# Three-layer token mixer with attention, convolution, retention, gating and feed-forward blocks

A Trainium2 kernel in Tile, and a series of changes to it. Each change is traced through the code, then its result is given.

The kernel runs 512 tokens of width 1024 through two layers of attention, convolution and gated feed-forward, then a third with retention and spatial gating. `w_fetch` loads each weight chunk by DMA into one of two raw slots; ScalarE writes its rounded high part, VectorE or GpSimd the remainder, into four slots of `whi` and `wlo`. `mm3` forms a product on TensorE from three matmuls into one of eight PSUM banks. `Flow` keeps an estimated clock that decides in which order the Python generators emit instructions. The framework orders the engines by tracked accesses and gives a slot again only after its tile's last accessor.

## The inputs

The reference program's inputs, by name, type and shape:

~~~text
x: float32 [1, 512, 1024]
norm_mix: float32 [2, 1024]
w_in: float32 [2, 1024, 4352]
q_norm: float32 [2, 64]
k_norm: float32 [2, 64]
sinks: float32 [2, 16]
conv_w: float32 [2, 31, 512]
conv_b: float32 [2, 512]
conv_ln_g: float32 [2, 512]
conv_ln_b: float32 [2, 512]
w_conv_out: float32 [2, 512, 1024]
w_out: float32 [2, 1024, 1024]
norm_ffn: float32 [2, 1024]
w_gate_up: float32 [2, 1024, 5632]
w_down: float32 [2, 2816, 1024]
g_pre_mix_2: float32 [1024]
w_in_2: float32 [1024, 7168]
ret_decay_logit_2: float32 [2, 4]
sgu_ln_g_2: float32 [1024]
sgu_ln_b_2: float32 [1024]
w_spatial_2: float32 [4, 128, 128]
b_spatial_2: float32 [4, 128]
w_ret_o_2: float32 [1024, 1024]
w_sgu_o_2: float32 [1024, 1024]
w_out_2: float32 [1024, 1024]
g_post_mix_2: float32 [1024]
g_pre_ffn_2: float32 [1024]
w_up_2: float32 [1024, 5632]
conv_w_2: float32 [3, 5632]
conv_b_2: float32 [5632]
w_down_2: float32 [2816, 1024]
g_post_ffn_2: float32 [1024]
~~~

## The kernel

This version passes the check below. Parts that the changes do not touch are left out, as marked.

~~~python
from contextlib import ExitStack
import numpy as np
import concourse.bass as bass
import concourse.tile as tile
from concourse import mybir
from concourse.masks import make_identity
from concourse._compat import with_exitstack
F32 = mybir.dt.float32
F32R = mybir.dt.float32r
I32 = mybir.dt.int32
AF = mybir.ActivationFunctionType
ALU = mybir.AluOpType
AX = mybir.AxisListType.X
P = 128
D = 1024
T = 512
NT = T // P
DEPTH = 2
DFF = 2816
NF = DFF // P
CONV_CH = 512
CONV_W = 31
EPS = 1e-6
C_K, C_V, C_U, C_UG, C_GA, C_GB = 1024, 1152, 1280, 1792, 2304, 3328
R_Q, R_K, R_V, R_G, S_U, S_V, A_R, A_S = 0, 512, 1024, 2048, 3072, 4096, 5120, 6144
NEG = -1e30
WBUFS = 4
MANUAL = 0
TLS = 1
CONV_SLACK = 2000
EARLY = 100
ATT_FLIGHT = 3
ATT_PACE = 500
MIX_POOL = 1
MIX_POOL2 = 0
def weight_plan():
    plan = []
    def a(name, layer, c0):
        plan.append(("A", name, layer, c0))
    def b(name, layer, ranges, nk=8):
        for k0 in range(0, nk, 2):
            plan.append(("B", name, layer, k0, ranges))
    for l in range(DEPTH):
        for c in range(4):
            a("w_in", l, C_U + c * P)
            a("w_in", l, C_UG + c * P)
        plan.append(("B4", "w_in", l, 0, C_K))
        plan.append(("B4", "w_in", l, 4, C_K))
        b("w_in", l, ((0, 512),))
        for c in range(4):
            a("w_in", l, C_GA + c * P)
        b("w_in", l, ((512, 512),))
        for c in range(4, 8):
            a("w_in", l, C_GA + c * P)
        for c in range(8):
            a("w_in", l, C_GB + c * P)
            if c % 2 == 0:
                plan.append(("A4", "w_conv_out", l, c * P))
        for h in range(2):
            b("w_out", l, ((h * 512, 512),))
        for j in range(NF):
            a("w_gate_up", l, j * P)
            a("w_gate_up", l, DFF + j * P)
        for h in range(2):
            b("w_down", l, ((h * 512, 512),), NF)
    n = "w_in_2"
    b(n, None, ((R_Q, 256), (R_K, 256)))
    b(n, None, ((R_V, 512),))
    b(n, None, ((R_G, 512),))
    for c in range(4):
        a(n, None, A_R + c * P)
    b(n, None, ((R_Q + 256, 256), (R_K + 256, 256)))
    b(n, None, ((R_V + 512, 512),))
    b(n, None, ((R_G + 512, 512),))
    for c in range(4, 8):
        a(n, None, A_R + c * P)
    for h in range(2):
        b(n, None, ((S_V + h * 512, 512),))
    for c in range(8):
        a("w_ret_o_2", None, c * P)
    for h in range(2):
        b(n, None, ((S_U + h * 512, 512),))
    for c in range(8):
        a(n, None, A_S + c * P)
    for c in range(8):
        a("w_sgu_o_2", None, c * P)
    for h in range(2):
        b("w_out_2", None, ((h * 512, 512),))
    for j in range(NF):
        a("w_up_2", None, j * P)
        a("w_up_2", None, DFF + j * P)
    for h in range(2):
        b("w_down_2", None, ((h * 512, 512),), NF)
    return plan
def pack_weights(inputs):
    chunks = []
    for spec in weight_plan():
# ... lines 98 to 104 left out
        elif spec[0] == "B":
            k0 = spec[3]
            rows = w[k0 * P:(k0 + 2) * P]
            c = np.concatenate([rows[:, s:s + n] for s, n in spec[4]], axis=1)
            c = c.reshape(2, P, 512).transpose(1, 0, 2)
        else:
            k0, c0 = spec[3], spec[4]
            c = w[k0 * P:(k0 + 4) * P, c0:c0 + 256].reshape(4, P, 256).transpose(1, 0, 2)
        chunks.append(c.reshape(P, 1024))
    return np.stack(chunks)
class Chain:
    def __init__(self, gen, at):
        self.gen, self.ct = gen, at
class Flow:
    def __init__(self):
        self.t = 0.0
        self.chains = []
        self.free = {}
        self.main = self.cur = Chain(None, 0.0)
        self.flags = {}
        self.banks = [0.0] * 8
    def op(self, e, dur):
        c = self.cur
        end = max(self.free.get(e, 0.0), c.ct) + dur
        self.free[e] = end
        c.ct = end + 90
    def pe(self, dur):
        c = self.cur
        self.t = max(self.t, c.ct if c is not self.main else 0.0) + dur
        c.ct = self.t + 120
    def start(self, gen):
        self.chains.append(Chain(gen, self.cur.ct))
    def step(self, c):
        was, self.cur = self.cur, c
        try:
            d = next(c.gen)
            if d:
                c.ct = max(c.ct, self.t + EARLY + d)
        except StopIteration:
            self.chains.remove(c)
        self.cur = was
    def poll(self):
        while self.chains:
            c = min(self.chains, key=lambda c: c.ct)
            if c.ct > self.t + EARLY:
                return
            self.step(c)
    def bank(self, n=1):
        while len(self.banks) < n:
            yield 200
    def take(self):
        b = min(self.banks)
        self.banks.remove(b)
        self.cur.ct = max(self.cur.ct, b)
        if self.cur is self.main:
            self.t = max(self.t, b)
    def give(self):
        self.banks.append(self.cur.ct)
    def done(self, *key):
        self.flags[key] = self.cur.ct
    def wait(self, *keys):
        while any(k not in self.flags for k in keys):
            yield 250
        self.cur.ct = max([self.cur.ct] + [self.flags[k] for k in keys])
    def have(self, *keys):
        if isinstance(keys[0], int):
            self.until(lambda: len(self.banks) >= keys[0])
        else:
            self.until(lambda: all(k in self.flags for k in keys))
            self.t = max([self.t] + [self.flags[k] for k in keys])
        self.main.ct = self.t
    def until(self, cond):
        while not cond():
            self.t = max(self.t, min(c.ct for c in self.chains) - EARLY)
            self.poll()
    def run(self, *gens):
        for g in gens:
            for keys in g:
                if keys:
                    self.have(*keys)
                self.main.ct = self.t
                self.poll()
                self.main.ct = self.t
    def drain(self):
        self.until(lambda: not self.chains)
class Engine:
    def __init__(self, flow, name, eng, cost):
        self._f, self._n, self._e, self._c = flow, name, eng, cost
    def __getattr__(self, what):
        fn = getattr(self._e, what)
        def call(out, *a, **k):
            r = fn(out, *a, **k)
            n = 1
            for v in out.shape[1:]:
                n *= v
            self._f.op(self._n, self._c(what, n, a, k))
            return r
        return call
def _dve_cost(what, n, a, k):
    if what in ("tensor_scalar", "tensor_copy", "memset"):
        return 60 + 0.55 * n
    if what in ("bn_stats", "tensor_reduce"):
        return 600
    return 60 + 1.13 * n
def _act_cost(what, n, a, k):
    return 95 + 0.83 * n + (95 if "accum_out" in k else 0)
def _pool_cost(what, n, a, k):
    if ALU.pow in a:
        return 150 + 190 * n
    if what in ("tensor_scalar", "affine_select", "iota", "memset"):
        return 120 + 0.93 * n
    return 130 + 2.1 * n
@with_exitstack
def tile_model(ctx: ExitStack, tc: tile.TileContext, d, out):
    nc = tc.nc
    flow = Flow()
    DVE = Engine(flow, "dve", nc.vector, _dve_cost)
    POOL = Engine(flow, "pool", nc.gpsimd, _pool_cost)
    ACT = Engine(flow, "act", nc.scalar, _act_cost)
    act, stt = ACT.activation, DVE.scalar_tensor_tensor
    class PE:
        @staticmethod
        def matmul(o, **k):
            nc.tensor.matmul(o, **k)
            n = 1
            for v in o.shape[1:]:
                n *= v
            flow.pe(max(107.0, 2.5 + n / 2.4))
        @staticmethod
        def transpose(o, i, ident):
            nc.tensor.transpose(o, i, ident)
            flow.pe(107.0)
    const = ctx.enter_context(tc.tile_pool(name="const", bufs=1))
    g8p = ctx.enter_context(tc.tile_pool(name="g8p", bufs=16))
    g4p = ctx.enter_context(tc.tile_pool(name="g4p", bufs=4))
    g2p = ctx.enter_context(tc.tile_pool(name="g2p", bufs=7))
    rawp = ctx.enter_context(tc.tile_pool(name="rawp", bufs=2))
    whp = ctx.enter_context(tc.tile_pool(name="whp", bufs=WBUFS))
    gbp = ctx.enter_context(tc.tile_pool(name="gbp", bufs=1))
    smp = ctx.enter_context(tc.tile_pool(name="smp", bufs=4))
    drp = ctx.enter_context(tc.tile_pool(name="drp", bufs=2, space=bass.MemoryType.DRAM))
    psp = ctx.enter_context(tc.tile_pool(name="psp", bufs=8, space=bass.MemoryType.PSUM))
    cnt = [0]
    def nm(s):
        cnt[0] += 1
        return f"{s}_{cnt[0]}"
    def g8(shape, dt=F32, s="g8"):
        return g8p.tile([P] + shape, dt, tag="g8", name=nm(s))
    def g4(shape, dt=F32, s="g4"):
        return g4p.tile([P] + shape, dt, tag="g4", name=nm(s))
    def g2(shape, dt=F32, s="g2"):
        return g2p.tile([P] + shape, dt, tag="g2", name=nm(s))
    def ps(shape, s="ps"):
        flow.take()
        return psp.tile([P] + shape, F32, tag="ps", name=nm(s))
    def sm(n, tag, bufs=2):
        return smp.tile([P, n], F32, tag=tag, name=nm(tag), bufs=bufs)
    def cst(shape, s, dt=F32):
        return const.tile([P] + shape, dt, tag=s, name=s)
    def f(ap):
        return ap.bitcast(F32)
    plan = weight_plan()
    wtiles = {}
    wpos = [0, 0]
    lo_pool = [0]
    def w_fetch():
        i = wpos[0]
        if i >= len(plan):
            return
        wpos[0] += 1
        raw = rawp.tile([P, 1024], F32, tag="raw", name=nm("raw"))
        hi = whp.tile([P, 1024], F32R, tag="whi", name=nm("whi"))
        lo = whp.tile([P, 1024], F32R, tag="wlo", name=nm("wlo"))
        nc.sync.dma_start(raw, d["w"][i])
        c = flow.cur
        ct, c.ct = c.ct, flow.t
        act(hi, raw, AF.Copy)
        e = POOL if lo_pool[0] and i % lo_pool[0] == 0 else DVE
        e.tensor_tensor(lo, raw, f(hi), ALU.subtract)
        flow.done("w", i)
        c.ct = ct
        wtiles[i] = (hi, lo)
    def w_next(*spec):
        i = wpos[1]
        wpos[1] += 1
        assert plan[i] == spec, (plan[i], spec)
        if i >= wpos[0]:
            w_fetch()
        flow.t = max(flow.t, flow.flags["w", i])
        return wtiles.pop(i)
    def w_done():
        w_fetch()
    def split(hi, lo, src, scale=None):
        if scale is None:
            act(hi, src, AF.Copy)
            DVE.tensor_tensor(lo, src, f(hi), ALU.subtract)
        else:
            act(hi, src, AF.Copy, scale=scale)
            stt(lo, src, scale, f(hi), ALU.mult, ALU.subtract)
    def mm3(o, lhs, rhs, start, stop):
        (lh, ll), (rh, rl) = lhs, rhs
        PE.matmul(o, lhsT=lh, rhs=rh, start=start, stop=False)
        PE.matmul(o, lhsT=lh, rhs=rl, start=False, stop=False)
        PE.matmul(o, lhsT=ll, rhs=rh, start=False, stop=stop)
    class Pair:
        def __init__(self, nk, s):
            self.s, self.t = nm(s), [None] * (nk // 4)
        def tiles(self, j):
            if self.t[j] is None:
                self.t[j] = (g8([4, 512], F32R, self.s + "h"), g8([4, 512], F32R, self.s + "l"))
            return self.t[j]
        def at(self, k, sl=slice(0, 512)):
            h, l = self.tiles(k // 4)
            return h[:, k % 4, sl], l[:, k % 4, sl]
        def put(self, k, src, scale=None):
            split(*self.at(k), src, scale)
            flow.done(self.s, k)
    def wsl(w, view, *idx):
        return tuple(t.rearrange(view[0], **view[1])[(slice(None),) + idx] for t in w)
    AV = ("p (k c) -> p k c", dict(k=8))
    BV = ("p (k c) -> p k c", dict(k=2))
    B4V = ("p (k c) -> p k c", dict(k=4))
    A4V = ("p (t k c) -> p t k c", dict(t=2, k=4))
    def fa(spec, at, evac, need=(), keep=False):
        w = w_next(*spec)
        if need:
            yield need
        yield 1,
        o = ps([512])
        for k in range(8):
            mm3(o, wsl(w, AV, k), at(k), k == 0, k == 7)
            if k < 7:
                yield
        w_done()
        evac(o)
        if not keep:
            flow.give()
        yield
    def fa_halved(specs, h, evac):
        yield 2,
        os = [ps([512]) for _ in specs]
        ws = [w_next(*s) for s in specs]
        for hf in range(2):
            yield (h.s, 2 * hf), (h.s, 2 * hf + 1)
            sl = slice(256 * hf, 256 * hf + 256)
            for o, w in zip(os, ws):
                for k in range(8):
                    mm3(o[:, sl], wsl(w, AV, k), h.at(k, sl), k == 0, k == 7)
                    yield
                if hf:
                    w_done()
        evac(*os)
        yield
    def fb(name, layer, ranges, at, cb, nk=8, tail=1, need=None):
        nch = nk // 2
        os = {}
        def mms(w, c, tt):
            for kk in range(2):
                k = 2 * c + kk
                if need and (tt == 0 or tail == nch):
                    yield need(k, tt)
                mm3(os[tt], at(k, slice(tt * P, tt * P + P)), wsl(w, BV, kk), k == 0, k == nk - 1)
                yield
        for c in range(nch - tail):
            w = w_next("B", name, layer, 2 * c, ranges)
            for tt in range(NT):
                if c == 0:
                    yield 1,
                    os[tt] = ps([512])
                yield from mms(w, c, tt)
            w_done()
        ws = [w_next("B", name, layer, 2 * c, ranges) for c in range(nch - tail, nch)]
        for tt in range(NT):
            if tail == nch:
                yield 1,
                os[tt] = ps([512])
            for c, w in zip(range(nch - tail, nch), ws):
                yield from mms(w, c, tt)
                if tt == NT - 1:
                    w_done()
            cb(tt, os[tt])
            yield
    class Rows:
        def __init__(self, src):
            self.t = [g8([2, D], s="x") for _ in range(2)]
            for tt in range(NT):
                nc.sync.dma_start(self[tt], src[tt * P:(tt + 1) * P, :])
        def __getitem__(self, tt):
            return self.t[tt // 2][:, tt % 2]
# ... lines 394 to 404 left out
    def gain(i):
        t = gbp.tile([P, D], F32, tag="gain", name=nm("gain"))
        nc.sync.dma_start(t, d["gains"][i:i + 1, :].broadcast_to([P, D]))
        return t
    def rstd_of(ss, n, size, tag):
        r = sm(n, tag)
        POOL.tensor_scalar(r, ss, 1.0 / size, EPS, ALU.mult, ALU.add)
        POOL.tensor_tensor(r, r, mhalf.broadcast_to([P, n]), ALU.pow)
        return r
    def ln_stats(aps, tag):
        n = len(aps)
        st = sm(6 * n, tag + "st")
        for i, ap in enumerate(aps):
            DVE.bn_stats(st[:, 6 * i:6 * i + 6], ap)
        mv = sm(2, tag + "mv")
        DVE.bn_aggr(mv, st.rearrange("p (n s) -> p n s", n=n))
        r = sm(1, tag + "r")
        POOL.tensor_scalar(r, mv[:, 1:2], EPS, None, ALU.add)
        POOL.tensor_tensor(r, r, mhalf, ALU.pow)
        return mv, r
    def transposes(srcs):
        yield from flow.bank()
        o = ps([4, P], "tp")
        for i, s in enumerate(srcs):
            PE.transpose(o[:, i], s, ident)
        yield
        return o
    def norm_chain(xs, pair, tt, g):
        h = g4([D], s="h")
        ss = sm(1, "ss")
        act(h, xs, AF.Square, accum_out=ss)
        yield
        r = rstd_of(ss, 1, D, "rs")
        yield
        stt(h, xs, r, g, ALU.mult, ALU.mult)
        yield
        cs = slice(tt * P, tt * P + P)
        for j in range(2):
            o = yield from transposes([h[:, (4 * j + i) * P:(4 * j + i + 1) * P] for i in range(4)])
            hh, hl = pair.tiles(j)
            split(hh[:, :, cs], hl[:, :, cs], o)
            flow.give()
        flow.done(pair.s, tt)
    def all_tt(h):
        return tuple((h.s, tt) for tt in range(NT))
    rt = cst([NT, 2, 16], "rt")
    nc.sync.dma_start(rt, d["rope"])
    g = gain(0)
    for _ in range(WBUFS):
        w_fetch()
    hT = Pair(8, "hT")
    for tt in range(NT):
        flow.start(norm_chain(xr[tt], hT, tt, g))
    flow.poll()
    x_dram = d["x"]
    def mix_layer(l, hT):
        qk = sm(160, "qk", 1)
        nc.sync.dma_start(qk, d["qk"][l:l + 1, :].broadcast_to([P, 160]))
        negsink = sm(16, "negsink", 1)
        sink = sm(16, "sink", 1)
        nc.sync.dma_start(sink, d["sinks"][l:l + 1, :].broadcast_to([P, 16]))
        cw = smp.tile([P, 4, 34], F32, tag="cw", name=nm("cw"), bufs=1)
        nc.sync.dma_start(cw, d["conv"][l])
        tq = smp.tile([P, NT, 2, 16], F32, tag="tq", name=nm("tq"), bufs=1)
        tk = smp.tile([P, NT, 2, 16], F32, tag="tk", name=nm("tk"), bufs=1)
# ... lines 470 to 490 left out
        def rope(hd, n, tab_, tt):
            t = g2([2, n, 16], s="rope")
            c = tab_[:, tt, 0].unsqueeze(1).broadcast_to([P, n, 16])
            s0 = tab_[:, tt, 1, 0:8].unsqueeze(1).broadcast_to([P, n, 8])
            s1 = tab_[:, tt, 1, 8:16].unsqueeze(1).broadcast_to([P, n, 8])
            POOL.tensor_tensor(t[:, 0], hd[:, :, 0:16], c, ALU.mult)
            POOL.tensor_tensor(t[:, 1, :, 0:8], hd[:, :, 8:16], s0, ALU.mult)
            POOL.tensor_tensor(t[:, 1, :, 8:16], hd[:, :, 0:8], s1, ALU.mult)
            POOL.tensor_tensor(hd[:, :, 0:16], t[:, 0], t[:, 1], ALU.add)
# ... lines 500 to 513 left out
        def k_chain(tt, o):
            pk = o[:, 0:128].rearrange("p (h e) -> p h e", h=2)
            pv = o[:, 128:256].rearrange("p (h e) -> p h e", h=2)
            split(vh[:, tt, :, 64:128], vl[:, tt, :, 64:128], pv)
            kn = yield from head_norm(pk, 2, "kn")
            POOL.tensor_tensor(kn[:, :, 16:64], kn[:, :, 16:64],
                               kg.unsqueeze(1).broadcast_to([P, 2, 48]), ALU.mult)
            rope(kn, 2, tk, tt)
            yield
            kd = g2([2, 2, 2, 64], F32R, "kd")
            for e in range(2):
                act(kd[:, :, 0, e], kn, AF.Copy)
            yield
            for e in range(2):
                DVE.tensor_tensor(kd[:, :, 1, e], kn, f(kd[:, :, 0, e]), ALU.subtract)
            yield
            o = yield from transposes([f(kd[:, i // 2, i % 2]).rearrange("p a b -> p (a b)") for i in range(4)])
            act(kT[:, :, tt * P:tt * P + P], o, AF.Copy)
            flow.give()
            flow.done("k", l, tt)
        def f_kv():
            ws = [w_next("B4", "w_in", l, 4 * c, C_K) for c in range(2)]
            for tt in range(NT):
                yield (hT.s, tt),
                yield 1,
                o = ps([256])
                for k in range(8):
                    mm3(o, hT.at(k, slice(tt * P, tt * P + P)), wsl(ws[k // 4], B4V, k % 4), k == 0, k == 7)
                    if k < 7:
                        yield
                    if tt == NT - 1 and k % 4 == 3:
                        w_done()
                flow.start(k_chain(tt, o))
                yield
        def q_chain(kv, tt, o):
            qn = yield from head_norm(o.rearrange("p (h e) -> p h e", h=8), 8, "qn")
            rope(qn, 8, tq, tt)
            yield
            qs = g4([8, 2, 64], F32R, "qs")
            act(qs[:, :, 0], qn, AF.Copy)
            yield
            DVE.tensor_tensor(qs[:, :, 1], qn, f(qs[:, :, 0]), ALU.subtract)
            yield
            if qT[kv][tt // 2] is None:
                qT[kv][tt // 2] = g8([2, 8, P], F32R, "qT")
            for j in range(2):
                o = yield from transposes([f(qs[:, 4 * j + i]).rearrange("p a b -> p (a b)") for i in range(4)])
                act(qT[kv][tt // 2][:, tt % 2, 4 * j:4 * j + 4], o, AF.Copy)
                flow.give()
            flow.done("q", l, kv, tt)
        def f_q(kv):
            return fb("w_in", l, ((kv * 512, 512),), hT.at, lambda tt, o: flow.start(q_chain(kv, tt, o)))
        at_ = {}
        def f_u(c):
            if not at_:
                at_["a"], at_["y"] = g8([4, 512], s="a"), g8([4, 512], s="y")
            po = []
            specs = [("A", "w_in", l, C_U + c * P), ("A", "w_in", l, C_UG + c * P)]
            def evac(pg):
                t = g2([512], s="tug")
                act(t, pg, AF.Tanh, scale=0.5)
                stt(at_["a"][:, c], t, 1.0, po[0], ALU.add, ALU.mult)
                flow.give()
                flow.done("a", l, c)
            if c == 0:
                yield from fa_halved(specs, hT, lambda u, ug: (po.append(u), evac(ug)))
            else:
                yield from fa(specs[0], hT.at, po.append, keep=True)
                yield from fa(specs[1], hT.at, evac)
        def conv_chain():
            def idle():
                while flow.free.get("dve", 0.0) > flow.t + CONV_SLACK:
                    yield 1
            for c in range(0, 4, 2):
                yield from flow.wait(("a", l, c), ("a", l, c + 1))
                y_t, a_t = at_["y"], at_["a"]
                for i in (c, c + 1):
                    yield from idle()
                    DVE.tensor_scalar(y_t[:, i], a_t[:, i], cw[:, i, 30:31], cw[:, i, 31:32], ALU.mult, ALU.add)
                for j in range(29, -1, -1):
                    s = 30 - j
                    for i in (c, c + 1):
                        yield from idle()
                        flow.cur.ct = flow.t
                        stt(y_t[:, i, s:], a_t[:, i, :512 - s], cw[:, i, j:j + 1], y_t[:, i, s:], ALU.mult, ALU.add)
            yield
            zt = g8([NT, 512], s="z")
            def rows(tt):
                o = yield from transposes([y_t[:, c, tt * P:tt * P + P] for c in range(4)])
                mv, r = ln_stats([o.rearrange("p a b -> p (a b)")], "cl")
                yield
                DVE.tensor_scalar(zt[:, tt], o, mv[:, 0:1], r, ALU.subtract, ALU.mult)
                flow.give()
                flow.done("z", l, tt)
            for tt in range(NT):
                flow.start(rows(tt))
            yield from flow.wait(*[("z", l, tt) for tt in range(NT)])
            at_["c"] = g8([4, 512], F32R, "ch"), g8([4, 512], F32R, "cl")
            def chans(c):
                o = yield from transposes([zt[:, tt, c * P:c * P + P] for tt in range(NT)])
                z = g2([512], s="zz")
                t = g2([512], s="zt")
                act(z, o, AF.Identity, scale=cw[:, c, 32:33], bias=cw[:, c, 33:34])
                flow.give()
                act(t, z, AF.Tanh, scale=0.5)
                yield
                stt(z, t, 1.0, z, ALU.add, ALU.mult)
                yield
                split(at_["c"][0][:, c], at_["c"][1][:, c], z)
                flow.done("c", l, c)
            for c in range(4):
                flow.start(chans(c))
            yield from flow.wait(*[("c", l, c) for c in range(4)])
            flow.done("conv", l)
        m_t = [None, None]
        units = []
        def f_ga(kv):
            m_t[kv] = g8([4, 512], s="m")
            for c in range(4):
                def evac(o):
                    act(m_t[kv][:, c], o, AF.Tanh, scale=0.5)
                    flow.done("ga", l, kv, c)
                yield from fa(("A", "w_in", l, C_GA + (4 * kv + c) * P), hT.at, evac)
        def att_unit(kv, n, par, st):
            k0 = 0 if n == 0 else 1
            cs = slice((n - k0) * P, (n + 1) * P)
            yield from flow.bank(2)
            sc = g2([4, P], s="sc")
            ss = []
            for b in range(2):
                s = ps([2, 256], "s")
                ss.append(s)
                for i in range(2):
                    h = par + 4 * b + 2 * i
                    q = qT[kv][n // 2][:, n % 2, h]
                    so = s[:, i, (1 - k0) * P:]
                    PE.matmul(so, lhsT=q, rhs=kT[:, 2 * kv, cs], start=True, stop=False)
                    PE.matmul(so, lhsT=q, rhs=kT[:, 2 * kv + 1, cs], start=False, stop=True)
            yield
            for b in range(2):
                act(sc[:, 2 * b:2 * b + 2], ss[b][:, :, P:], AF.Copy)
            yield
            if n > 0:
                for b in range(2):
                    DVE.copy_predicated(sc[:, 2 * b:2 * b + 2],
                                        cau_m.unsqueeze(1).broadcast_to([P, 2, P]), ss[b][:, :, :P])
                    flow.give()
            else:
                flow.give()
                flow.give()
                POOL.affine_select(sc, sc, [[0, 4], [-1, P]], ALU.is_ge, NEG, base=0, channel_multiplier=1)
                yield
            st["s"] = True
            hs = slice(8 * kv + par, 8 * kv + 8, 2)
            mx, den, es = sm(4, "mx", 4), sm(4, "den", 4), sm(4, "es", 4)
            DVE.tensor_reduce(mx, sc, AX, ALU.max)
            stt(mx, mx, -1.0, negsink[:, hs], ALU.mult, ALU.min)
            DVE.tensor_tensor(es, sink[:, hs], mx, ALU.add)
            yield
# ... lines 673 to 694 left out
            st["pp"] = pp
            flow.done("pp", l, kv, n, par)
            if par == 1:
                yield from flow.wait(("pp", l, kv, n, 0))
                yield from flow.wait(*[("ga", l, kv, c) for c in range(4)])
                yield from flow.bank()
                pps = (st["prev"]["pp"], pp)
                op = ps([4, P], "pv")
                for pr in range(2):
                    vs = slice(64, 192) if pr == 0 else slice(0, 128)
                    for j in range(1 - k0, 2):
                        tt = n - 1 + j
                        mm3(op, (vh[:, tt, kv, vs], vl[:, tt, kv, vs]), (pps[pr][:, j, 0], pps[pr][:, j, 1]),
                            pr == 0 and j == 1 - k0, pr == 1 and j == 1)
                st["prev"]["done"] = True
                yield
                ms = m_t[kv][:, :, n * P:(n + 1) * P]
                stt(ms, ms, 1.0, op, ALU.add, ALU.mult)
                flow.give()
                flow.done("att", l, kv, n)
                st["done"] = True
        def attention(kv):
            for n in range(NT):
                yield from flow.wait(("k", l, n), ("q", l, kv, n))
                for par in range(2):
                    while sum("done" not in u for u in units) >= ATT_FLIGHT:
                        yield 200
                    st = {"prev": units[-1] if units else None}
                    units.append(st)
                    flow.cur.ct = flow.t
                    flow.start(att_unit(kv, n, par, st))
                    yield
                    while "s" not in st:
                        yield 200
                    yield ATT_PACE
            flow.done("launched", l, kv)
        def att1():
            yield from flow.wait(("launched", l, 0))
            yield from attention(1)
        mT = Pair(8, "mT")
        def f_gb(c, wc):
            t = g2([512], s="tgb")
            yield from fa(("A", "w_in", l, C_GB + c * P), hT.at, lambda o: act(t, o, AF.Tanh, scale=0.5))
            if c % 2 == 0:
                wc.append(w_next("A4", "w_conv_out", l, c * P))
            yield ("conv", l),
            yield 1,
            o = ps([512])
            for k in range(4):
                mm3(o, wsl(wc[-1], A4V, c % 2, k), (at_["c"][0][:, k], at_["c"][1][:, k]), k == 0, k == 3)
                if k < 3:
                    yield
            if c % 2:
                w_done()
            stt(t, t, 1.0, o, ALU.add, ALU.mult)
            flow.give()
            def merge():
                yield from flow.wait(*[("att", l, c // 4, n) for n in range(NT)])
                stt(t, t, 0.5, m_t[c // 4][:, c % 4], ALU.mult, ALU.add)
                yield
                mT.put(c, t, 0.5)
            flow.start(merge())
            yield
        flow.start(conv_chain())
        flow.run(f_u(0))
        lo_pool[0] = MIX_POOL
        flow.run(*[f_u(c) for c in range(1, 4)])
        flow.start(attention(0))
        flow.run(f_kv(), f_q(0), f_ga(0))
        flow.start(att1())
        flow.run(f_q(1), f_ga(1))
        lo_pool[0] = MIX_POOL2
        wc = []
        flow.run(*[f_gb(c, wc) for c in range(8)])
        lo_pool[0] = 0
        return mT
    def add_x(h, xr, hT, g, dst):
        def chain(tt, o):
            xs = xr[tt][:, h * 512:h * 512 + 512]
            DVE.tensor_tensor(xs, xs, o, ALU.add)
            flow.give()
            if h == 1:
                yield
                nc.sync.dma_start(dst[tt * P:(tt + 1) * P, :], xr[tt])
                yield from norm_chain(xr[tt], hT, tt, g)
        return lambda tt, o: flow.start(chain(tt, o))
    class GT:
        def __init__(self):
            self.s = nm("gT")
            self.t = [(g8([4, 512], F32R, "gh"), g8([4, 512], F32R, "gl")) for _ in range(5)]
            self.e = [(g2([512], F32R, "gh"), g2([512], F32R, "gl")) for _ in range(NF - 20)]
        def at(self, k, sl=slice(0, 512)):
            if k >= 20:
                return tuple(t[:, sl] for t in self.e[k - 20])
            return tuple(t[:, k % 4, sl] for t in self.t[k // 4])
    def f_pair(specs, h, halved, fin):
        if halved:
            yield from fa_halved(specs, h, lambda *o: flow.start(fin(*o)))
        else:
            os = []
            for i, s in enumerate(specs):
                yield from fa(s, h.at, os.append, () if i else all_tt(h), keep=True)
            flow.start(fin(*os))
            yield
    def new_rows():
        return drp.tile([T, D], F32, tag="xd", name=nm("xd"))
    for l in range(DEPTH):
        mT = mix_layer(l, hT)
        g = gain(2 + l)
        xr, dst, hT = Rows(x_dram), new_rows(), Pair(8, "hT")
        for h in range(2):
            flow.run(fb("w_out", l, ((h * 512, 512),), mT.at, add_x(h, xr, hT, g, dst), tail=3 if h else 1,
                        need=lambda k, tt: ((mT.s, k),)))
        x_dram = dst
        gT = GT()
        for j in range(NF):
            def fin(pg, pu, j=j):
                t = g2([512], s="sg")
                act(t, pg, AF.Silu)
                flow.give()
                yield
                DVE.tensor_tensor(t, t, pu, ALU.mult)
                flow.give()
                yield
                split(*gT.at(j), t)
                flow.done(gT.s, j)
            flow.run(f_pair([("A", "w_gate_up", l, j * P), ("A", "w_gate_up", l, DFF + j * P)], hT, j == 0, fin))
        g = gain(1 if l == 0 else 4)
        xr, dst, hT = Rows(x_dram), new_rows(), Pair(8, "hT")
        for h in range(2):
            flow.run(fb("w_down", l, ((h * 512, 512),), gT.at, add_x(h, xr, hT, g, dst), nk=NF, tail=3 if h else 1,
                        need=lambda k, tt: ((gT.s, k),)))
        x_dram = dst
    rcs = g2([2, NT, 64], s="rcs")
# ... lines 829 to 838 left out
    def decay_log():
# ... lines 840 to 850 left out
        stt(e1, e1, 2.0, e3, ALU.mult, ALU.mult)
        DVE.tensor_scalar(lg, lg, 0.0, None, ALU.min)
        DVE.tensor_tensor(lg, lg, e1, ALU.subtract)
        DVE.tensor_scalar(lg[:, 4:8], lg[:, 4:8], -1.0, None, ALU.mult)
        flow.done("lg")
    def decay_table(hd):
        it = g4([896], I32, "iota")
        POOL.iota(it, [[1, 896]], base=-384, channel_multiplier=-1)
        t2 = g4([896], s="dec2")
        DVE.tensor_copy(t2, it)
        t = g4([896], s="decay")
        POOL.tensor_scalar(t, t2, 0.0, lg[:, hd:hd + 1], ALU.max, ALU.mult)
        DVE.tensor_scalar(t2, t2, 0.0, lg[:, 4 + hd:5 + hd], ALU.min, ALU.mult)
        DVE.tensor_tensor(t, t, t2, ALU.add)
        act(t, t, AF.Exp)
        return t
    oT = []
    DK = float(np.float32(128 ** -0.5))
# ... lines 869 to 895 left out
        def cb_v(tt, o):
            split(R.vh[:, tt], R.vl[:, tt], o)
            flow.give()
            flow.done("rv", p, tt)
        yield from fb(n2, None, ((R_V + p * 512, 512),), hT.at, cb_v)
        R.sg = g8([NT, 512], s="rsg")
        def g_chain(tt, o):
            act(R.sg[:, tt], o, AF.Tanh, scale=0.5)
            yield
            stt(R.sg[:, tt], R.sg[:, tt], 1.0, o, ALU.add, ALU.mult)
            flow.give()
            flow.done("rg", p, tt)
        flow.start(ret_chain(p, R))
        yield from fb(n2, None, ((R_G + p * 512, 512),), hT.at, lambda tt, o: flow.start(g_chain(tt, o)))
    def ret_chain(p, R):
        yield from flow.wait(("lg",))
        for i in range(2):
            dec = decay_table(2 * p + i)
            yield
            yield from flow.wait(*[(k, p, tt) for k in ("rq", "rv") for tt in range(NT)])
            s_of = {}
            def s_part(mt, i=i, dec=dec):
# ... lines 918 to 934 left out
            for mt in range(NT):
                if mt + 1 < NT:
                    flow.start(s_part(mt + 1))
                yield from flow.wait(("rs", p, i, mt))
                yield
                sh, sl = s_of[mt]
# ... lines 941 to 945 left out
                yield
            yield from flow.wait(*[("rg", p, tt) for tt in range(NT)])
            for nt in range(NT):
                o = os[nt // 2][:, nt % 2]
# ... lines 950 to 967 left out
    def f_ar(i):
        m_t[i] = g8([4, 512], s="m")
        for c in range(4):
            yield from fa(("A", n2, None, A_R + (4 * i + c) * P), hT.at,
                          lambda o: act(m_t[i][:, c], o, AF.Tanh, scale=0.5))
# ... lines 973 to 994 left out
    def cb_sv(h):
        def cb(tt, o):
            act(svr[tt // 2][:, tt % 2, h * 512:h * 512 + 512], o, AF.Gelu_apprx_tanh)
            flow.give()
            if h == 1:
                flow.start(sv_chain(tt))
        return cb
    for h in range(2):
        flow.run(fb(n2, None, ((S_V + h * 512, 512),), hT.at, cb_sv(h)))
    def at_o(k, sl=slice(0, 512)):
        return tuple(t[:, k % 4, sl] for t in oT[k // 4])
    def f_ro(c):
        def evac(o):
            ms = m_t[c // 4][:, c % 4]
            stt(ms, ms, 1.0, o, ALU.add, ALU.mult)
        return fa(("A", "w_ret_o_2", None, c * P), at_o, evac, (("ro", 0), ("ro", 1)))
    flow.run(*[f_ro(c) for c in range(8)])
    ut = [g8([2, D], s="u") for _ in range(2)]
    def cb_u(h):
        def cb(tt, o):
            act(ut[tt // 2][:, tt % 2, h * 512:h * 512 + 512], o, AF.Gelu_apprx_tanh)
            flow.give()
            if h == 1:
                flow.done("u", tt)
        return cb
# ... lines 1020 to 1022 left out
    def mix_chain(tp):
        for tt in (2 * tp, 2 * tp + 1):
            yield from flow.wait(("sv", tt), ("u", tt))
        for gi in range(4):
            cs = slice(gi * 256, gi * 256 + 256)
# ... lines 1028 to 1050 left out
    for c in range(8):
        def evac(o):
            t = tas[c // 4][:, c % 4]
            stt(t, t, 1.0, o, ALU.add, ALU.mult)
            stt(t, m_t[c // 4][:, c % 4], 0.5, t, ALU.mult, ALU.add)
            mT.put(c, t, 0.5)
        flow.run(fa(("A", "w_sgu_o_2", None, c * P), yT.at, evac, ((yT.s, 0), (yT.s, 1))))
    def post(last, gpost, xr):
# ... lines 1059 to 1075 left out
        def cb(h):
            def cb_(tt, o):
                if h == 0:
                    act(y0[:, tt], o, AF.Copy)
                    j = g2([512], s="junk")
                    act(j, o, AF.Square, accum_out=s0[:, tt:tt + 1])
                    flow.give()
                else:
                    flow.start(chain(tt, o))
            return cb_
        return cb
    def store(xr, dst, then):
        def last(tt):
            nc.sync.dma_start(dst[tt * P:(tt + 1) * P, :], xr[tt])
            yield from then(tt)
        return last
    gp = gain(5)
    gn = g4([D], s="gain2")
    nc.sync.dma_start(gn, d["gains"][6:7, :].broadcast_to([P, D]))
    xr, dst, hT = Rows(x_dram), new_rows(), Pair(8, "hT")
    cb = post(store(xr, dst, lambda tt: norm_chain(xr[tt], hT, tt, gn)), gp, xr)
    x_dram = dst
    for h in range(2):
        flow.run(fb("w_out_2", None, ((h * 512, 512),), mT.at, cb(h), tail=3 if h else 1,
                    need=lambda k, tt: ((mT.s, k),)))
    cv = smp.tile([P, 2, NF, 4], F32, tag="cw", name="cv", bufs=1)
    nc.sync.dma_start(cv, d["conv2"])
    gT = GT()
    def conv3(o, i, j):
        t = g2([512], s="c3")
        act(t, o, AF.Identity, scale=cv[:, i, j, 1:2], bias=cv[:, i, j, 3:4])
        stt(t[:, 1:512], o[:, 0:511], cv[:, i, j, 0:1], t[:, 1:512], ALU.mult, ALU.add)
        stt(t[:, 0:511], o[:, 1:512], cv[:, i, j, 2:3], t[:, 0:511], ALU.mult, ALU.add)
        flow.give()
        return t
    for j in range(NF):
        def fin(pa, pb, j=j):
            ta = conv3(pa, 0, j)
            tb = conv3(pb, 1, j)
            yield
            act(ta, ta, AF.Gelu_apprx_tanh)
            yield
            DVE.tensor_tensor(ta, ta, tb, ALU.mult)
            yield
            split(*gT.at(j), ta)
            flow.done(gT.s, j)
        flow.run(f_pair([("A", "w_up_2", None, j * P), ("A", "w_up_2", None, DFF + j * P)], hT, j == 0, fin))
    gp = gain(7)
    xr2 = Rows(x_dram)
    cb = post(store(xr2, out, lambda tt: iter(())), gp, xr2)
    for h in range(2):
        flow.run(fb("w_down_2", None, ((h * 512, 512),), gT.at, cb(h), nk=NF, tail=3 if h else 1,
                    need=lambda k, tt: ((gT.s, k),)))
    flow.drain()
def _host_arrays(inputs):
# ... lines 1131 to 1137 left out
    def cs(ang):
        ang = ang.astype(np.float64)
        return np.cos(ang).astype(np.float32), np.sin(ang).astype(np.float32)
# ... lines 1141 to 1159 left out
def kernel(**inputs):
    import concourse.bacc as _bacc
    from concourse.bass_utils import run_bass_kernel_spmd as _run
    nc = _bacc.Bacc("TRN2", target_bir_lowering=False, num_devices=1)
    arrays, d = {}, {}
    for name, arr in _host_arrays(inputs).items():
        arrays[f"in_{name}_dram"] = arr
        d[name] = nc.dram_tensor(f"in_{name}_dram", arr.shape, mybir.dt.from_np(arr.dtype), kind="ExternalInput").ap()
    o = nc.dram_tensor("out_0_dram", (T, D), F32, kind="ExternalOutput").ap()
    with tile.TileContext(nc, schedule_with_timeline_sim=bool(TLS)) as tc:
        if MANUAL:
            with tc.manual_schedule():
                tile_model(tc, d, o)
        else:
            tile_model(tc, d, o)
    r = _run(nc, [arrays], core_ids=[0])
    return r.results[0]["out_0_dram"].reshape(1, T, D)
~~~

## The check

Each version is built for the chip and then run in the instruction-level simulator with its race detector on. The run must end, and the outputs must be finite and agree with the reference within bounds. A version can fail by a data race (a PSUM bank conflict among them), a semaphore race, a deadlock, NaN or inf, wrong values, a read of memory that it has not written, or a refusal by the build. The simulator fills memory that was never written with NaN and refuses most reads of bytes that still belong to an earlier tile. Tile gives a tile its slot at its first write; tiles of one tag take their slots in the order in which the code first writes them, while other ready work may be reordered; a deadlock over slots is found when the kernel is built.

## Change 1, to the kernel above

~~~diff
--- before.py
+++ after.py
@@ -24,14 +24,13 @@
 C_K, C_V, C_U, C_UG, C_GA, C_GB = 1024, 1152, 1280, 1792, 2304, 3328
 R_Q, R_K, R_V, R_G, S_U, S_V, A_R, A_S = 0, 512, 1024, 2048, 3072, 4096, 5120, 6144
 NEG = -1e30
-WBUFS = 4
-MANUAL = 0
-TLS = 1
-CONV_SLACK = 2000
-EARLY = 100
-ATT_FLIGHT = 3
+AHEAD = 3
+MANUAL = 1
+CONV_SLACK = 0
+EARLY = 0
+ATT_FLIGHT = 4
 ATT_PACE = 500
-MIX_POOL = 1
+MIX_POOL = 3
 MIX_POOL2 = 0
 def weight_plan():
     plan = []
@@ -239,7 +238,7 @@
     g4p = ctx.enter_context(tc.tile_pool(name="g4p", bufs=4))
     g2p = ctx.enter_context(tc.tile_pool(name="g2p", bufs=7))
     rawp = ctx.enter_context(tc.tile_pool(name="rawp", bufs=2))
-    whp = ctx.enter_context(tc.tile_pool(name="whp", bufs=WBUFS))
+    whp = ctx.enter_context(tc.tile_pool(name="whp", bufs=4))
     gbp = ctx.enter_context(tc.tile_pool(name="gbp", bufs=1))
     smp = ctx.enter_context(tc.tile_pool(name="smp", bufs=4))
     drp = ctx.enter_context(tc.tile_pool(name="drp", bufs=2, space=bass.MemoryType.DRAM))
@@ -288,12 +287,10 @@
         i = wpos[1]
         wpos[1] += 1
         assert plan[i] == spec, (plan[i], spec)
-        if i >= wpos[0]:
+        while wpos[0] < min(len(plan), i + 1 + AHEAD):
             w_fetch()
         flow.t = max(flow.t, flow.flags["w", i])
         return wtiles.pop(i)
-    def w_done():
-        w_fetch()
     def split(hi, lo, src, scale=None):
         if scale is None:
             act(hi, src, AF.Copy)
@@ -335,7 +332,6 @@
             mm3(o, wsl(w, AV, k), at(k), k == 0, k == 7)
             if k < 7:
                 yield
-        w_done()
         evac(o)
         if not keep:
             flow.give()
@@ -351,8 +347,6 @@
                 for k in range(8):
                     mm3(o[:, sl], wsl(w, AV, k), h.at(k, sl), k == 0, k == 7)
                     yield
-                if hf:
-                    w_done()
         evac(*os)
         yield
     def fb(name, layer, ranges, at, cb, nk=8, tail=1, need=None):
@@ -372,7 +366,6 @@
                     yield 1,
                     os[tt] = ps([512])
                 yield from mms(w, c, tt)
-            w_done()
         ws = [w_next("B", name, layer, 2 * c, ranges) for c in range(nch - tail, nch)]
         for tt in range(NT):
             if tail == nch:
@@ -380,8 +373,6 @@
                 os[tt] = ps([512])
             for c, w in zip(range(nch - tail, nch), ws):
                 yield from mms(w, c, tt)
-                if tt == NT - 1:
-                    w_done()
             cb(tt, os[tt])
             yield
     class Rows:
@@ -450,8 +441,6 @@
     rt = cst([NT, 2, 16], "rt")
     nc.sync.dma_start(rt, d["rope"])
     g = gain(0)
-    for _ in range(WBUFS):
-        w_fetch()
     hT = Pair(8, "hT")
     for tt in range(NT):
         flow.start(norm_chain(xr[tt], hT, tt, g))
@@ -541,8 +530,6 @@
                     mm3(o, hT.at(k, slice(tt * P, tt * P + P)), wsl(ws[k // 4], B4V, k % 4), k == 0, k == 7)
                     if k < 7:
                         yield
-                    if tt == NT - 1 and k % 4 == 3:
-                        w_done()
                 flow.start(k_chain(tt, o))
                 yield
         def q_chain(kv, tt, o):
@@ -744,8 +731,6 @@
                 mm3(o, wsl(wc[-1], A4V, c % 2, k), (at_["c"][0][:, k], at_["c"][1][:, k]), k == 0, k == 3)
                 if k < 3:
                     yield
-            if c % 2:
-                w_done()
             stt(t, t, 1.0, o, ALU.add, ALU.mult)
             flow.give()
             def merge():
@@ -1166,7 +1151,7 @@
         arrays[f"in_{name}_dram"] = arr
         d[name] = nc.dram_tensor(f"in_{name}_dram", arr.shape, mybir.dt.from_np(arr.dtype), kind="ExternalInput").ap()
     o = nc.dram_tensor("out_0_dram", (T, D), F32, kind="ExternalOutput").ap()
-    with tile.TileContext(nc, schedule_with_timeline_sim=bool(TLS)) as tc:
+    with tile.TileContext(nc) as tc:
         if MANUAL:
             with tc.manual_schedule():
                 tile_model(tc, d, o)
~~~

The change fetches weights AHEAD chunks ahead inside w_next instead of through w_done, emits under manual_schedule, and resets the pacing constants. Two things are to be checked: whether each whi/wlo slot that a fetch reuses has its last matmul emitted earlier, including in fb with tail=3 and for wc in f_gb, and whether interleaved rows and att_unit chains emit each shared slot's last reader before its reuse.

`f_u(0)` runs `fa_halved`, where `ws = [w_next(*s) for s in specs]` requests chunks 0 and 1 before any `mm3`. With AHEAD = 3 the first request emits chunks 0 to 3 and fills the four whi slots. The second emits chunk 4, whose `act(hi, raw, AF.Copy)` needs chunk 0's slot, while chunk 0's matmuls come later in the code. They read hT. At `flow.poll()` each norm_chain emits at most its Square, after which its ct is past `flow.t`, so the `split` activations that write hT follow chunk 4's activation.

manual_schedule keeps emission order, and the Trainium skill ("TensorE: Matmul & The Clock Gate") gives ScalarE a strict FIFO. Chunk 4's activation waits for chunk 0's matmuls, they wait for hT, and hT's activations stand behind chunk 4's. The circle closes before `fb` or wc is reached.

At the second place, four rows chains share two clmv slots. Their transposes put them 788 apart while `ln_stats` adds at least 1483 to ct, so a third `bn_aggr` precedes the first reading `tensor_scalar` once other work delays VectorE or GpSimd by more than 93. Such a second fault would lie after `f_u(0)`, so the weight circle is met first.

Verdict: it deadlocks.

Result: the version deadlocked.

~~~text
DeadlockException: Deadlock detected!
Tile raw_64_386 (needed by I-389, InstDMACopy from kernel.py::277) is waiting for a slot of tag 'raw' of pool 'rawp' (bufs=2); all of that tag's slots are held by raw_32_162, raw_60_355.
Tile whi_33_163 (needed by I-166, InstActivation from kernel.py::195) is waiting for a slot of tag 'whi' of pool 'whp' (bufs=4); all of that tag's slots are held by whi_21_139, whi_24_145, whi_27_151, whi_30_157.
If the tiles on a line above must be live at the same time, raise bufs= for their tag or give some of them another tag.
  line 1154, in kernel: with tile.TileContext(nc) as tc:
~~~

## Change 2, to the kernel above

~~~diff
--- before.py
+++ after.py
@@ -24,14 +24,12 @@
 C_K, C_V, C_U, C_UG, C_GA, C_GB = 1024, 1152, 1280, 1792, 2304, 3328
 R_Q, R_K, R_V, R_G, S_U, S_V, A_R, A_S = 0, 512, 1024, 2048, 3072, 4096, 5120, 6144
 NEG = -1e30
-WBUFS = 4
-MANUAL = 0
-TLS = 1
-CONV_SLACK = 2000
-EARLY = 100
-ATT_FLIGHT = 3
+AHEAD = 3
+CONV_SLACK = 0
+EARLY = 0
+ATT_FLIGHT = 4
 ATT_PACE = 500
-MIX_POOL = 1
+MIX_POOL = 3
 MIX_POOL2 = 0
 def weight_plan():
     plan = []
@@ -139,7 +137,7 @@
         try:
             d = next(c.gen)
             if d:
-                c.ct = max(c.ct, self.t + EARLY + d)
+                c.ct = max(c.ct, self.t + d)
         except StopIteration:
             self.chains.remove(c)
         self.cur = was
@@ -239,7 +237,7 @@
     g4p = ctx.enter_context(tc.tile_pool(name="g4p", bufs=4))
     g2p = ctx.enter_context(tc.tile_pool(name="g2p", bufs=7))
     rawp = ctx.enter_context(tc.tile_pool(name="rawp", bufs=2))
-    whp = ctx.enter_context(tc.tile_pool(name="whp", bufs=WBUFS))
+    whp = ctx.enter_context(tc.tile_pool(name="whp", bufs=4))
     gbp = ctx.enter_context(tc.tile_pool(name="gbp", bufs=1))
     smp = ctx.enter_context(tc.tile_pool(name="smp", bufs=4))
     drp = ctx.enter_context(tc.tile_pool(name="drp", bufs=2, space=bass.MemoryType.DRAM))
@@ -335,7 +333,6 @@
             mm3(o, wsl(w, AV, k), at(k), k == 0, k == 7)
             if k < 7:
                 yield
-        w_done()
         evac(o)
         if not keep:
             flow.give()
@@ -351,8 +348,6 @@
                 for k in range(8):
                     mm3(o[:, sl], wsl(w, AV, k), h.at(k, sl), k == 0, k == 7)
                     yield
-                if hf:
-                    w_done()
         evac(*os)
         yield
     def fb(name, layer, ranges, at, cb, nk=8, tail=1, need=None):
@@ -372,7 +367,6 @@
                     yield 1,
                     os[tt] = ps([512])
                 yield from mms(w, c, tt)
-            w_done()
         ws = [w_next("B", name, layer, 2 * c, ranges) for c in range(nch - tail, nch)]
         for tt in range(NT):
             if tail == nch:
@@ -380,8 +374,6 @@
                 os[tt] = ps([512])
             for c, w in zip(range(nch - tail, nch), ws):
                 yield from mms(w, c, tt)
-                if tt == NT - 1:
-                    w_done()
             cb(tt, os[tt])
             yield
     class Rows:
@@ -450,8 +442,6 @@
     rt = cst([NT, 2, 16], "rt")
     nc.sync.dma_start(rt, d["rope"])
     g = gain(0)
-    for _ in range(WBUFS):
-        w_fetch()
     hT = Pair(8, "hT")
     for tt in range(NT):
         flow.start(norm_chain(xr[tt], hT, tt, g))
@@ -541,8 +531,6 @@
                     mm3(o, hT.at(k, slice(tt * P, tt * P + P)), wsl(ws[k // 4], B4V, k % 4), k == 0, k == 7)
                     if k < 7:
                         yield
-                    if tt == NT - 1 and k % 4 == 3:
-                        w_done()
                 flow.start(k_chain(tt, o))
                 yield
         def q_chain(kv, tt, o):
@@ -583,7 +571,7 @@
         def conv_chain():
             def idle():
                 while flow.free.get("dve", 0.0) > flow.t + CONV_SLACK:
-                    yield 1
+                    yield 200
             for c in range(0, 4, 2):
                 yield from flow.wait(("a", l, c), ("a", l, c + 1))
                 y_t, a_t = at_["y"], at_["a"]
@@ -598,18 +586,15 @@
                         stt(y_t[:, i, s:], a_t[:, i, :512 - s], cw[:, i, j:j + 1], y_t[:, i, s:], ALU.mult, ALU.add)
             yield
             zt = g8([NT, 512], s="z")
-            def rows(tt):
+            for tt in range(NT):
                 o = yield from transposes([y_t[:, c, tt * P:tt * P + P] for c in range(4)])
                 mv, r = ln_stats([o.rearrange("p a b -> p (a b)")], "cl")
                 yield
                 DVE.tensor_scalar(zt[:, tt], o, mv[:, 0:1], r, ALU.subtract, ALU.mult)
                 flow.give()
-                flow.done("z", l, tt)
-            for tt in range(NT):
-                flow.start(rows(tt))
-            yield from flow.wait(*[("z", l, tt) for tt in range(NT)])
+            yield
             at_["c"] = g8([4, 512], F32R, "ch"), g8([4, 512], F32R, "cl")
-            def chans(c):
+            for c in range(4):
                 o = yield from transposes([zt[:, tt, c * P:c * P + P] for tt in range(NT)])
                 z = g2([512], s="zz")
                 t = g2([512], s="zt")
@@ -620,10 +605,6 @@
                 stt(z, t, 1.0, z, ALU.add, ALU.mult)
                 yield
                 split(at_["c"][0][:, c], at_["c"][1][:, c], z)
-                flow.done("c", l, c)
-            for c in range(4):
-                flow.start(chans(c))
-            yield from flow.wait(*[("c", l, c) for c in range(4)])
             flow.done("conv", l)
         m_t = [None, None]
         units = []
@@ -744,8 +725,6 @@
                 mm3(o, wsl(wc[-1], A4V, c % 2, k), (at_["c"][0][:, k], at_["c"][1][:, k]), k == 0, k == 3)
                 if k < 3:
                     yield
-            if c % 2:
-                w_done()
             stt(t, t, 1.0, o, ALU.add, ALU.mult)
             flow.give()
             def merge():
@@ -1166,11 +1145,7 @@
         arrays[f"in_{name}_dram"] = arr
         d[name] = nc.dram_tensor(f"in_{name}_dram", arr.shape, mybir.dt.from_np(arr.dtype), kind="ExternalInput").ap()
     o = nc.dram_tensor("out_0_dram", (T, D), F32, kind="ExternalOutput").ap()
-    with tile.TileContext(nc, schedule_with_timeline_sim=bool(TLS)) as tc:
-        if MANUAL:
-            with tc.manual_schedule():
-                tile_model(tc, d, o)
-        else:
-            tile_model(tc, d, o)
+    with tile.TileContext(nc) as tc:
+        tile_model(tc, d, o)
     r = _run(nc, [arrays], core_ids=[0])
     return r.results[0]["out_0_dram"].reshape(1, T, D)
~~~

The change removes every w_done call and the opening fetches, so that w_next fetches on demand, serialises the end of conv_chain, and leaves ordering to the default scheduler. Two things are to be checked: whether the single w_fetch in w_next always produces chunk i before wtiles and flow.flags are read, and whether conv_chain emits all writes of zt and at_["c"] before their readers.

`wpos = [0, 0]` starts both counters together, and `w_next` takes `i = wpos[1]`. With `wpos[0]` equal to i, `if i >= wpos[0]:` runs one `w_fetch`, which raises `wpos[0]` to i+1, sets `flow.done("w", i)` and stores `wtiles[i]` before it returns. Both counters are then i+1, so the next call meets the same state. `assert plan[i] == spec` indexes the plan first, so the early return in `w_fetch` is not taken. A `tail=3` block holds only three chunks open and a block with `tail == nch` four, so four slots suffice.

conv_chain is now one generator. Each pass over tt emits its transposes, `ln_stats` and the `tensor_scalar` into `zt[:, tt]`, so each mv is read before the next pass takes one of the two slots. All four writes precede the first transpose of zt, and the access tracking orders VectorE before TensorE.

The loop over c then emits four `split` calls into `at_["c"]` before `flow.done("conv", l)`. In `f_gb`, `yield ("conv", l),` makes `flow.have` poll until that flag exists, so the reading `mm3` follows every write.

Verdict: it passes the check.

Result: the version passed the check.

## Change 3, on top of change 2

~~~diff
--- before.py
+++ after.py
@@ -286,12 +286,10 @@
         i = wpos[1]
         wpos[1] += 1
         assert plan[i] == spec, (plan[i], spec)
-        if i >= wpos[0]:
+        while wpos[0] < min(len(plan), i + 1 + AHEAD):
             w_fetch()
         flow.t = max(flow.t, flow.flags["w", i])
         return wtiles.pop(i)
-    def w_done():
-        w_fetch()
     def split(hi, lo, src, scale=None):
         if scale is None:
             act(hi, src, AF.Copy)
~~~

The change makes w_next fetch until AHEAD chunks beyond the requested one have been emitted, and deletes the unused w_done. Two things are to be checked: whether the four whi and wlo slots can always be released to fetched chunks while fb holds three tail tiles or f_gb holds wc, and whether both readers of each raw tile finish before its rawp slot is reloaded.

For a `tail=3` block let b be the chunk used just before the tail. Its matmuls are emitted, then `w_next` for b+1, b+2 and b+3 emits b+4, b+5 and b+6. Chunk b+4 takes b's slot; b+5 and b+6 wait for b+1 and b+2. The tail's matmuls read b+1 to b+3, which are resident, the activations, and four `os[tt]` banks first written at `c == 0`; none reads b+5 or b+6.

For wc as chunk j, `w_next` for j+1 emits j+4, which waits until one of chunks j to j+3 is released. The matmuls on j in the odd `f_gb` need j, j+1 and `at_["c"]`; j+4 is first read after that `f_gb` call. In `fa_halved` chunk 4 waits for chunk 0, but ready hT activations may be scheduled ahead of it. Each slot is therefore released without needing the chunk that waits for it.

A raw tile's readers are `act(hi, raw, AF.Copy)` and the subtraction into lo. The DMA of chunk i+2 waits until both readers of raw i or of raw i+1 are done. They need only that tile's load and whi and wlo slots released by earlier chunks, so the chain runs strictly backwards in i.

Verdict: it passes the check.

Result: the version passed the check.
